# A change to a kernel

A Trainium2 kernel in Tile. Each change is traced through the code before it is run; then its result is given, and at the end why.

## The inputs

From the reference program:

~~~python
D_MODEL = 1024
BATCH = 1
SEQ = 2048
DEPTH = 1
CHUNK = 64
D_MLSTM = D_MODEL // 2
D_POOL = D_MODEL - D_MLSTM
N_HEADS = 4
HEAD_DIM = D_MLSTM // N_HEADS
CONV_WIDTH = 4
POOL_WINDOWS = (2, 4, 8, 16)
N_POOL_GROUPS = len(POOL_WINDOWS)
POOL_GROUP_DIM = D_POOL // N_POOL_GROUPS
N_EXPERT_GROUPS = 4
EXPERTS_PER_GROUP = 8
N_EXPERTS = N_EXPERT_GROUPS * EXPERTS_PER_GROUP
TOP_K = 2
D_EXPERT = D_MODEL // 2
MOE_BLOCK = 128
EPS = 1e-6
COL_U = 0
COL_V = COL_U + D_MLSTM
COL_O = COL_V + D_MLSTM
COL_I = COL_O + D_MLSTM
COL_F = COL_I + N_HEADS
COL_P = COL_F + N_HEADS
IN_COLS = COL_P + D_POOL
kernel_name = "hybrid_mlstm_pool_hmoe_block"
_drawn_inputs = setup_inputs
def setup_inputs(seed: int = 0) -> dict:
    key = jax.random.key(seed)
    ks = jax.random.split(key, 28)
    L = DEPTH
    def nrm(k, shape, scale):
        return jax.random.normal(k, shape, jnp.float32) * scale
    return {
        'x': nrm(ks[0], (BATCH, SEQ, D_MODEL), 1.0),
        'c': nrm(ks[1], (BATCH, D_MODEL), 1.0),
        'ada_w': nrm(ks[2], (L, D_MODEL, 6 * D_MODEL), D_MODEL ** -0.5),
        'ada_b': nrm(ks[3], (L, 6 * D_MODEL), 0.02),
        'norm1_g': 1.0 + nrm(ks[4], (L, D_MODEL), 0.02),
        'w_in': nrm(ks[5], (L, D_MODEL, IN_COLS), D_MODEL ** -0.5),
        'conv_w': nrm(ks[6], (L, CONV_WIDTH, D_MLSTM), CONV_WIDTH ** -0.5),
        'conv_b': nrm(ks[7], (L, D_MLSTM), 0.02),
        'w_q': nrm(ks[8], (L, N_HEADS, HEAD_DIM, HEAD_DIM), HEAD_DIM ** -0.5),
        'w_k': nrm(ks[9], (L, N_HEADS, HEAD_DIM, HEAD_DIM), HEAD_DIM ** -0.5),
        'b_igate': nrm(ks[10], (L, N_HEADS), 0.1),
        'b_fgate': jnp.linspace(3.0, 6.0, N_HEADS, dtype=jnp.float32)[None, :] + nrm(ks[11], (L, N_HEADS), 0.1),
        'mlstm_norm_g': 1.0 + nrm(ks[12], (L, D_MLSTM), 0.02),
        'mlstm_skip': 1.0 + nrm(ks[13], (L, D_MLSTM), 0.1),
        'w_pool': nrm(ks[14], (L, N_POOL_GROUPS, POOL_GROUP_DIM, POOL_GROUP_DIM), POOL_GROUP_DIM ** -0.5),
        'b_pool': nrm(ks[15], (L, D_POOL), 0.02),
        'pool_scale': 1.0 + nrm(ks[16], (L, D_POOL), 0.1),
        'w_out': nrm(ks[17], (L, D_MODEL, D_MODEL), D_MODEL ** -0.5),
        'norm2_g': 1.0 + nrm(ks[18], (L, D_MODEL), 0.02),
        'w_router_group': nrm(ks[19], (L, D_MODEL, N_EXPERT_GROUPS), D_MODEL ** -0.5),
        'b_router_group': nrm(ks[20], (L, N_EXPERT_GROUPS), 0.01),
        'w_router_expert': nrm(ks[21], (L, D_MODEL, N_EXPERTS), D_MODEL ** -0.5),
        'b_router_expert': nrm(ks[22], (L, N_EXPERTS), 0.01),
        'w_expert_gate': nrm(ks[23], (L, N_EXPERTS, D_MODEL, D_EXPERT), D_MODEL ** -0.5),
        'w_expert_up': nrm(ks[24], (L, N_EXPERTS, D_MODEL, D_EXPERT), D_MODEL ** -0.5),
        'w_expert_down': nrm(ks[25], (L, N_EXPERTS, D_EXPERT, D_MODEL), D_EXPERT ** -0.5),
        'final_g': 1.0 + nrm(ks[26], (D_MODEL,), 0.02),
    }
def setup_inputs(seed=0):
    import zlib
    import numpy as np
    out = dict(_drawn_inputs(seed))
    spreads = {}
    factors = {'b_igate': 200.0,
     'mlstm_norm_g': 3.791,
     'b_pool': 3.513,
     'b_router_group': 14.089,
     'b_router_expert': 15.047,
     'final_g': 21.64,
     'norm2_g': 2.682}
    for name, (base, spread) in spreads.items():
        noise = np.random.default_rng([zlib.crc32(name.encode()), seed]).standard_normal(out[name].shape)
        drawn = base * np.exp(spread * noise) if base else spread * noise
        out[name] = jnp.asarray(drawn.astype(out[name].dtype))
    for name, factor in factors.items():
        out[name] = (out[name] * factor).astype(out[name].dtype)
    return out
~~~

## The kernel

This version passes the check below. Parts that the changes do not touch are left out, as marked.

~~~python
from contextlib import ExitStack
import concourse.bass as bass
import concourse.tile as tile
from concourse import mybir
from concourse.bass import ds
from concourse._compat import with_exitstack
F32 = mybir.dt.float32
F32R = mybir.dt.float32r
BF16 = mybir.dt.bfloat16
I32 = mybir.dt.int32
AF = mybir.ActivationFunctionType
OP = mybir.AluOpType
AX = mybir.AxisListType
PSUM = bass.MemoryType.PSUM
DRAM = bass.MemoryType.DRAM
P = 128
T = 2048
D = 1024
# ... lines 19 to 21 left out
EPS = 1e-6
NE = 32
# ... lines 24 to 26 left out
KT = D // P
CH = 512
NT = CH // P
NC = T // CH
CAP = T
# ... lines 32 to 35 left out
NB = 3
SF = 2
SR = P // 2
# ... lines 39 to 41 left out
def row_ap(ap, n, parts=P):
    return bass.AP(tensor=ap.tensor, offset=ap.offset, ap=[[0, parts], [1, n]])
@with_exitstack
def body(ctx, tc, x, c, ada_w, ada_b, norm1_g, w_in, conv_w, conv_b, w_q, w_k, b_igate, b_fgate,
# ... lines 46 to 48 left out
    V, S, G, PE, SP = nc.vector, nc.scalar, nc.gpsimd, nc.tensor, nc.sync
    x2 = x.rearrange("b s d -> (b s) d")
    o2 = out.rearrange("b s d -> (b s) d")
    dram = ctx.enter_context(tc.tile_pool(name="dram", bufs=1, space=DRAM))
    acc = dram.tile([T, D], F32, name="acc")
    h2d = dram.tile([T, D], F32, name="h2d")
    table = dram.tile([NE * CAP, 2], F32, name="table")
    const = ctx.enter_context(tc.tile_pool(name="const", bufs=1))
    ident = const.tile([P, P], F32, name="ident")
    V.memset(ident, 1.0)
    G.affine_select(ident, ident, pattern=[[-1, P]], compare_op=OP.is_equal, fill=0.0, base=0, channel_multiplier=1)
    gfd = dram.tile([1, D], F32, name="gfd")
    mad = dram.tile([NC, NH, 2, NT, P], F32, name="mad")
    base_e = const.tile([P, NE], F32, name="base_e")
    G.iota(base_e, pattern=[[CAP, NE]], base=0, channel_multiplier=0, allow_small_or_imprecise_dtypes=True)
    carry = const.tile([P, NE], F32, name="carry")
    V.memset(carry, 0.0)
    slots = const.tile([P, NB, 2, NE], F32, name="slots")
    gts = [slots[:, b, 1, :] for b in range(NB)]
    gix = [const.tile([P, NE], I32, name=f"gix{b}") for b in range(NB)]
    six = [const.tile([P, NE], I32, name=f"six{b}") for b in range(NB)]
    lim = const.tile([P, NE], F32, name="lim")
    pay_l = const.tile([P, 2, 2, 2], F32, name="pay_l")
    si_l = const.tile([P, 2, 2], I32, name="si_l")
    place = const.tile([NE, NB, NE], F32, name="place")
# ... lines 74 to 80 stand in the diff
            G.iota(place[:, b, at], pattern=[[step, n]], base=first_rank, channel_multiplier=0,
                   allow_small_or_imprecise_dtypes=True)
    def full_at(q):
        return rank_at[q] < N_FULL
    def half_at(q):
        return N_FULL <= rank_at[q] < N_FULL + N_HALF
    def open_at(q):
        return q != NE - 1 and (rank_at[q] < OPEN_HALF or N_FULL + N_HALF <= rank_at[q] < OPEN_NONE or q < SF)
    ecol = const.tile([P, 1], F32, name="ecol")
    G.iota(ecol, pattern=[[0, 1]], base=0, channel_multiplier=1, allow_small_or_imprecise_dtypes=True)
    def indices(b, cols, pin=lambda i: i):
        tok = slots[:, b, 0, cols]
        pin(V.tensor_scalar(gix[b][:, cols], tok, float(T - 1), None, op0=OP.min))
        pin(V.tensor_copy(six[b][:, cols], tok))
    hx = ctx.enter_context(tc.tile_pool(name="hx", bufs=1))
# ... lines 96 to 99 left out
    def rsqrt(pool, v, shape, name, pin=lambda i: i):
        y = pool.tile(shape, F32, name=name)
        t = pool.tile(shape, F32, name=name + "_t")
        pin(V.tensor_scalar(y.bitcast(I32), v.bitcast(I32), -0.5, 1597463007.0, op0=OP.mult, op1=OP.add))
        for _ in range(3):
            pin(V.scalar_tensor_tensor(t, v, -0.5, y, op0=OP.mult, op1=OP.mult))
            pin(V.tensor_tensor(t, t, y, op=OP.mult))
            pin(V.scalar_tensor_tensor(y, t, 1.5, y, op0=OP.add, op1=OP.mult))
        return y
# ... lines 109 to 112 left out
    with ExitStack() as actx:
        ca = actx.enter_context(tc.tile_pool(name="ca", bufs=1))
        wk = actx.enter_context(tc.tile_pool(name="wk", bufs=2))
        small = actx.enter_context(tc.tile_pool(name="small", bufs=2))
# ... lines 117 to 134 left out
        S.dma_start(ab, bass.AP(tensor=ada_b.tensor, offset=ada_b.offset, ap=[[KT, P], [D, 2], [1, KT]]))
# ... lines 136 to 145 left out
        def ada_sum(six, a, slow=False):
            for j in range(KT):
                w = wk.tile([P, D], F32, name="adaw", tag="x1", bufs=NT)
                first(SP.dma_start(w, aw[:, j, six * D:(six + 1) * D]))
                sc = silc[:, j:j + 1]
                if slow:
                    S.activation(a if j == 0 else w, w, AF.Copy, scale=sc)
                    if j:
                        G.tensor_tensor(a, a, w, op=OP.add)
                elif j == 0:
# ... lines 156 to 159 left out
        def ada_col(six, dst, bias, g):
            a = wk.tile([P, D], F32, name="adaacc", tag="bcs", bufs=2)
            yield from ada_sum(six, a)
# ... lines 163 to 169 left out
        def ada_row(six, dst, g, slow=False):
            yield from ada_sum(six, dst, slow)
            for _ in range(6 if slow else 0):
                yield
            for hf in range(2):
                s = slice(hf * 512, hf * 512 + 512)
                b = wk.tile([P, 512], F32, name="adab", tag="xrh", bufs=3)
                SP.dma_start(b, row_ap(ada_b[0, six * D + hf * 512:six * D + hf * 512 + 512], 512))
# ... lines 178 to 213 left out
        hhs = [hx.tile([P, KT // 2, CH], F32R, name="hh", tag="h", bufs=4) for _ in range(2)]
        hls = [hx.tile([P, KT // 2, CH], F32R, name="hl", tag="h", bufs=4) for _ in range(2)]
# ... lines 216 to 236 left out
        def fetch(spec):
            kind, g, kh = spec
            ks = slice(kh * HK, (kh + 1) * HK)
            if kind == "w":
                raw = hx.tile([P, 2, 512], F32, name="wraw", tag=f"wraw{pos[0] % 2}")
                SP.dma_start(raw, w_out[0, kh * 2 * P:(kh + 1) * 2 * P, g * 512:g * 512 + 512]
                             .rearrange("(i p) n -> p i n", p=P))
            else:
                w = 264 if (kind, g) == ("v", 0) else 256
                raw = hx.tile([P, HK, w], F32, name="wraw", tag=f"wraw{pos[0] % 2}")
                c0 = cols_of[kind] + g * 256
                first(SP.dma_start(raw[:, :, 0:256], wi[:, ks, c0:c0 + 256]))
                if w == 264:
                    G.tensor_copy(raw[:, :, 256:264], wif[:, ks, :])
            raw_q.append(raw)
        def prepare():
            raw = raw_q.pop(0)
            hi = hx.tile(list(raw.shape), F32R, name="whi", tag="whi", bufs=2)
            lo = hx.tile(list(raw.shape), F32R, name="wlo", tag="wlo", bufs=2)
            for i in split(hi, lo, raw):
                first(i)
            unit_q.append((hi, lo))
# ... lines 259 to 319 left out
        def out_w(ch, hf, tiles, ss, need_y):
            cs = slice(hf * 512, hf * 512 + 512)
            t0, nt = tiles[0], len(tiles)
            tk = slice(t0 * P, (t0 + nt) * P)
            pb = [big([P, 512]) for _ in tiles]
            for n, kk in enumerate((2, 3, 0, 1)):
# ... lines 326 to 329 left out
                for i in range(2):
# ... lines 331 to 335 left out
                    ys.append((yh, yl))
# ... lines 337 to 346 left out
            for t in tiles:
                r = (ch * NT + t) * P
                xr = wk.tile([P, 512], F32, name="xrh", bufs=3)
                SP.dma_start(xr, x2[r:r + P, cs])
                if hf == 0:
                    x1s[ch, t] = wk.tile([P, D], F32, name="x1", bufs=NT)
                x1 = x1s[ch, t]
                V.tensor_tensor(x1[:, cs], pb[t - t0], gate_a[:, cs], op=OP.mult)
                (V if nt < NT or (hf and t % 2) else G).tensor_tensor(x1[:, cs], x1[:, cs], xr, op=OP.add)
                if hf:
                    SP.dma_start(acc[r:r + P, :], x1)
                junk = wk.tile([P, 512], BF16, name="junk2", tag="junk2", bufs=1)
                S.activation(junk, x1[:, cs], AF.Square, accum_out=ss[:, t:t + 1, hf:hf + 1])
            urgent.close()
        def make_hT(ch):
            ss = small.tile([P, NT], F32, name="ss1")
            xs = [xqs[ch, t] for t in range(NT)]
            for t in range(NT):
                junk = wk.tile([P, D], BF16, name="junk", tag="t2k", bufs=2)
                S.activation(junk, xs[t], AF.Square, accum_out=ss[:, t:t + 1])
            V.tensor_scalar(ss, ss, 1.0 / D, EPS, op0=OP.mult, op1=OP.add)
            rs = rsqrt(small, ss, [P, NT], "rs1")
# ... lines 369 to 575 left out
        def second(ch, ss2, tiles):
            t0, nt = tiles[0], len(tiles)
            last = ch == NC - 1 and tiles[-1] == NT - 1
            ss = small.tile([P, nt], F32, name="ss2s")
            V.tensor_tensor(ss, ss2[:, t0:t0 + nt, 0], ss2[:, t0:t0 + nt, 1], op=OP.add)
            V.tensor_scalar(ss, ss, 1.0 / D, EPS, op0=OP.mult, op1=OP.add)
            rs = rsqrt(small, ss, [P, nt], "rs2")
# ... lines 583 to 826 left out
        first(V.tensor_tensor(bps, bp, pscl, op=OP.mult))
# ... lines 828 to 839 left out
        G.affine_select(pen, pen, pattern=[[1, P]], compare_op=OP.is_ge, fill=1.0e30, base=0, channel_multiplier=-1)
        upper = ca.tile([P, P], BF16, name="upper")
        V.memset(upper, 1.0)
        G.affine_select(upper, upper, pattern=[[1, P]], compare_op=OP.is_gt, fill=0.0, base=0, channel_multiplier=-1)
# ... lines 844 to 848 left out
        G.iota(i32m, pattern=[[1, NE]], base=0, channel_multiplier=0, allow_small_or_imprecise_dtypes=True)
        i128 = ca.tile([P, P], F32, name="i128")
        G.iota(i128, pattern=[[1, P]], base=0, channel_multiplier=0, allow_small_or_imprecise_dtypes=True)
        iott = ca.tile([P, T // P], F32, name="iott")
        G.iota(iott, pattern=[[P, T // P]], base=0, channel_multiplier=1, allow_small_or_imprecise_dtypes=True)
# ... lines 854 to 859 left out
        first(V.memset(fill[:, :, 0:1], 2.0 * T))
# ... lines 861 to 865 left out
        for ch in range(NC):
            if ch:
                load_x(ch + 1)
            if ch == 0:
                ada = ada_rest()
                side.append(ada)
            else:
                side.append(second(ch - 1, ss2, range(NT)))
                if ch == NC - 1:
                    side.append(table_slots())
# ... lines 876 to 909 left out
            def need_y():
                finish(ml)
                if not done:
                    for _ in y_mul():
                        pass
                    done.append(1)
            done = []
            for tiles in groups(ch):
# ... lines 918 to 921 left out
                if ch == NC - 1:
                    side.append(second(ch, ss2, tiles))
# ... lines 924 to 926 left out
    def late_blocks(lp):
# ... lines 928 to 934 left out
        keep = tc.keep_in_program_order
        shut = [q for q in range(NE) if not open_at(q)]
        runs = []
        for q in shut:
            for r in runs:
                if half_at(q) == half_at(r[0]) and full_at(q) == full_at(r[0]) and (len(r) == 1 or q - r[-1] == r[1] - r[0]):
                    r.append(q)
                    break
            else:
                runs.append([q])
        runs = [(r, slice(r[0], r[-1] + 1, r[1] - r[0] if len(r) > 1 else 1)) for r in runs]
# ... lines 946 to 949 left out
        for b in range(1, CAP // P):
            for r, at in runs if b < NB else [(None, slice(0, NE))]:
                if r and b == 1 and full_at(r[0]):
                    continue
                least = P + SR if r and b == 1 and half_at(r[0]) else b * P
                keep(V.scalar_tensor_tensor(nb[:, at], cnts[0:1, at], float(least), nb[:, at], op0=OP.is_gt, op1=OP.add))
                yield
        keep(V.tensor_tensor_scan(inc, one, nb, 0.0, op0=OP.mult, op1=OP.add))
# ... lines 958 to 962 left out
        keep(V.tensor_reduce(ej, le, axis=AX.X, op=OP.add))
# ... lines 964 to 968 left out
        for r, at in runs:
            keep(V.memset(one[:, at], 2.0 if full_at(r[0]) else 1.0))
            yield
        keep(V.tensor_tensor(nb, nb, one, op=OP.add))
# ... lines 973 to 979 left out
        keep(V.tensor_reduce(jj, le, axis=AX.X, op=OP.add))
        yield
        keep(V.tensor_tensor(bj, bj, jj, op=OP.subtract))
# ... lines 983 to 991 left out
    with ExitStack() as mctx:
        cm = mctx.enter_context(tc.tile_pool(name="cm", reuse_waits="tile", bufs=1))
        wb = mctx.enter_context(tc.tile_pool(name="wb", reuse_waits="tile", bufs=2))
        ps = mctx.enter_context(tc.tile_pool(name="psm", reuse_waits="tile", bufs=2, space=PSUM))
        late = late_blocks(cm)
# ... lines 997 to 999 left out
        raws, units, xgs, loads = {}, {}, {}, []
        cnt_p = cm.tile([1, NE], I32, name="cnt_p")
        def load(e):
            if e >= NE:
                return
            if e < SF:
# ... lines 1006 to 1010 left out
            for m, src in enumerate((eg, eu)):
                for h in range(2):
                    raw = hx.tile([P, 4, 512], F32, name="eraw", tag="h", bufs=4)
                    loads.append(SP.dma_start(raw, src[:, h * 4:h * 4 + 4, :]))
                    raws[e, m, 2 * h], raws[e, m, 2 * h + 1] = raw[:, 0:2, :], raw[:, 2:4, :]
            for q in range(4):
                raw = hx.tile([P, 1, D], F32, name="eraw", tag="whi" if q < 2 else "wlo", bufs=2)
                loads.append(SP.dma_start(raw, ed[:, q:q + 1, :]))
                raws[e, 2, q] = raw
        keep = tc.keep_in_program_order
        on_pool = ((1, 1), (2, 1), (2, 3))
        def split_w(e, m, qs=range(4)):
# ... lines 1023 to 1025 left out
            for q in qs:
                bufs = 2 if m == 0 and q < 2 else 1
                hi = wb.tile([P, n, w], F32R, name="ehi", tag=f"ehi{m}{q}", bufs=bufs)
                lo = wb.tile([P, n, w], F32R, name="elo", tag=f"elo{m}{q}", bufs=bufs)
                i, j = split(hi, lo, raws[e, m, q], G if (m, q) in on_pool else V)
# ... lines 1031 to 1033 left out
        def gather(e, b, n=P):
            if e >= NE:
                return
            xg = xgs[e, 1] if b == 2 else hx.tile([P, D], F32, name="xg", tag=f"wraw{b}")
            keep(G.indirect_dma_start(out=xg[0:n], out_offset=None, in_=h2d[:, :], bounds_check=T - 1, oob_is_err=False,
                                      in_offset=bass.IndirectOffsetOnAxis(ap=gix[b][0:n, e:e + 1], axis=0)))
            xgs[e, b] = xg
        def gather_further(e):
            if e < NE and full_at(e):
                gather(e, 1)
            elif e < NE and half_at(e):
                gather(e, 1, SR)
        def x_t(e, b):
            xg = xgs[e, b]
            n = "" if b == 0 else "i"
            xh = wb.tile([P, KT, P], F32R, name="xh" + n, bufs=1)
            xl = wb.tile([P, KT, P], F32R, name="xl" + n, bufs=1)
            for q in range(2):
                p_ = ps.tile([P, 4, P], F32, name="pxt", tag="pxt", bufs=2)
                for j in range(4):
                    PE.transpose(p_[:, j, :], xg[:, q * 4 + j::KT], ident)
                s = slice(q * 4, q * 4 + 4)
                keep(S.activation(xh[:, s, :], p_, AF.Copy))
                keep(V.tensor_tensor(xl[:, s, :], p_, xh[:, s, :].bitcast(F32), op=OP.subtract))
            return xh, xl
# ... lines 1059 to 1062 left out
        class Block:
            def __init__(self, e, b, x):
                self.e, self.b, (self.xh, self.xl) = e, b, x
                self.pg = ps.tile([P, DE], F32, name="pg", bufs=1)
                self.a = wb.tile([P, DE], F32, name="act", bufs=1)
                self.ah = wb.tile([P, 4, P], F32R, name="ah", bufs=1)
                self.al = wb.tile([P, 4, P], F32R, name="al", bufs=1)
                self.pus, self.py, self.y = {}, {}, None
            def gate(self, k0=0, k1=KT):
                for k in range(k0, k1):
                    hi, lo = units[self.e, 0, k // 2]
                    mm3(self.pg, self.xh[:, k, :], self.xl[:, k, :], hi[:, k % 2, :], lo[:, k % 2, :], k == 0, k == KT - 1)
            def silu(self):
                keep(S.activation(self.a, self.pg, AF.Silu))
            def up(self, h, k0=0, k1=KT):
                if k0 == 0:
                    self.pus[h] = ps.tile([P, 256], F32, name="pu", bufs=2)
                cs = slice(h * 256, h * 256 + 256)
                for k in range(k0, k1):
                    hi, lo = units[self.e, 1, k // 2]
                    mm3(self.pus[h], self.xh[:, k, :], self.xl[:, k, :], hi[:, k % 2, cs], lo[:, k % 2, cs], k == 0,
                        k == KT - 1)
            def gated(self, h):
                cs = slice(h * 256, h * 256 + 256)
                keep(V.tensor_tensor(self.a[:, cs], self.a[:, cs], self.pus[h], op=OP.mult))
            def turn(self, h):
                p_ = ps.tile([P, 2, P], F32, name="pat", bufs=1)
                for j in range(2):
                    PE.transpose(p_[:, j, :], self.a[:, (2 * h + j) * P:(2 * h + j + 1) * P], ident)
                s = slice(2 * h, 2 * h + 2)
                keep(S.activation(self.ah[:, s, :], p_, AF.Copy))
                keep(V.tensor_tensor(self.al[:, s, :], p_, self.ah[:, s, :].bitcast(F32), op=OP.subtract))
            def down(self, k, hf):
                if hf not in self.py:
                    self.py[hf] = ps.tile([P, 512], F32, name=f"py{hf}", bufs=1)
                hi, lo = units[self.e, 2, k]
                cs = slice(hf * 512, hf * 512 + 512)
                mm3(self.py[hf], self.ah[:, k, :], self.al[:, k, :], hi[:, 0, cs], lo[:, 0, cs], k == 0, k == 3)
            def weigh(self, hf):
                if self.y is None:
                    self.y = wb.tile([P, D], F32, name="y", bufs=1)
                cs = slice(hf * 512, hf * 512 + 512)
                keep(V.scalar_tensor_tensor(self.y[:, cs], self.py[hf], gts[self.b][:, self.e:self.e + 1], gate_f[:, cs],
                                            op0=OP.mult, op1=OP.mult))
            def add(self):
                keep(G.indirect_dma_start(out=acc[:, :], in_=self.y, in_offset=None, bounds_check=T - 1, oob_is_err=False,
# ... lines 1109 to 1116 stand in the diff
                self.pus, self.py, self.as_ = {}, {}, None
# ... lines 1118 to 1124 stand in the diff
            def mm2(self, out_, a, bh, bl, first, last):
                PE.matmul(out_, a, bh, start=first, stop=False)
                PE.matmul(out_, a, bl, start=False, stop=last)
            def added(self, out_, p_):
                keep(S.activation(out_, p_[SR:P, :], AF.Copy))
                keep(V.tensor_tensor(out_, p_[0:SR, :], out_, op=OP.add))
            def gate(self):
                self.pg = ps.tile([P, DE], F32, name="pgs", tag="py0", bufs=1)
                for k in range(KT):
                    hi, lo = units[self.e, 0, k // 2]
                    self.mm2(self.pg, self.xs[:, k, :], hi[:, k % 2, :], lo[:, k % 2, :], k == 0, k == KT - 1)
            def silu(self):
                for h in range(2):
                    cs = slice(h * 256, h * 256 + 256)
                    self.added(self.a[:, cs], self.pg[:, cs])
                for h in range(2):
                    cs = slice(h * 256, h * 256 + 256)
                    keep(S.activation(self.a[:, cs], self.a[:, cs], AF.Silu))
            def up(self, h, k0=0, k1=KT):
                if k0 == 0:
                    self.pus[h] = ps.tile([P, 256], F32, name="pu", bufs=2)
                cs = slice(h * 256, h * 256 + 256)
                for k in range(k0, k1):
                    hi, lo = units[self.e, 1, k // 2]
                    self.mm2(self.pus[h], self.xs[:, k, :], hi[:, k % 2, cs], lo[:, k % 2, cs], k == 0, k == KT - 1)
            def gated(self, h):
                cs = slice(h * 256, h * 256 + 256)
                t_ = self.y[:, cs]
                self.added(t_, self.pus[h])
                keep(V.tensor_tensor(self.a[:, cs], self.a[:, cs], t_, op=OP.mult))
            def turn(self, h):
                if self.as_ is None:
                    self.as_ = wb.tile([P, 4, P], F32R, name="ahl", tag="ah", bufs=1) if self.within else \
                        hx.tile([P, 4, P], F32R, name="ahl", tag="wraw1")
                p_ = ps.tile([P, 2, SR], F32, name="pas", tag="pat", bufs=1)
                for j in range(2):
                    PE.transpose(p_[:, j, :], self.a[:, (2 * h + j) * P:(2 * h + j + 1) * P], ident[0:SR, 0:SR])
                s = slice(2 * h, 2 * h + 2)
                keep(S.activation(self.as_[:, s, 0:SR], p_, AF.Copy))
                keep(V.tensor_tensor(self.as_[:, s, SR:P], p_, self.as_[:, s, 0:SR].bitcast(F32), op=OP.subtract))
            def down(self, k, hf):
                if hf not in self.py:
                    self.py[hf] = ps.tile([P, 512], F32, name="pys", tag=f"py{hf}", bufs=1)
                hi, lo = units[self.e, 2, k]
                cs = slice(hf * 512, hf * 512 + 512)
                self.mm2(self.py[hf], self.as_[:, k, :], hi[:, 0, cs], lo[:, 0, cs], k == 0, k == 3)
# ... lines 1171 to 1177 stand in the diff
                                          out_offset=bass.IndirectOffsetOnAxis(ap=self.at[0:SR, self.e:self.e + 1], axis=0),
                                          compute_op=OP.add))
        def core(e, b, x, after=lambda m: None):
            A = Block(e, b, x)
            A.gate()
            A.silu()
            after("silu")
            A.up(0)
            A.gated(0)
            after("up0")
            A.up(1, 0, KT // 2)
            A.turn(0)
            A.up(1, KT // 2, KT)
            A.gated(1)
            after("up1")
            for hf in range(2):
                A.down(0, hf)
            A.turn(1)
            after("turn")
            for hf in range(2):
                A.down(1, hf)
            after("down")
            for k in (2, 3):
                for hf in range(2):
                    A.down(k, hf)
# ... lines 1203 to 1210 stand in the diff
            H.silu()
            H.up(0)
            H.gated(0)
            H.up(1, 0, KT // 2)
            H.turn(0)
            H.up(1, KT // 2, KT)
            H.gated(1)
            H.down(0, 0)
            H.down(0, 1)
            H.down(1, 0)
            H.turn(1)
            H.down(1, 1)
            for hf in range(2):
                for k in (2, 3):
                    H.down(k, hf)
                H.weigh(hf)
# ... lines 1227 to 1233 stand in the diff
            A.gate(KT // 2, KT)
            A.silu()
            H.gate()
            after("silu")
            A.up(0)
            A.gated(0)
            H.silu()
            A.up(1)
            A.gated(1)
            after("up0")
            H.up(0, 0, KT // 2)
            A.turn(0)
            H.up(0, KT // 2, KT)
            H.gated(0)
            A.turn(1)
            H.up(1)
            H.gated(1)
            after("up1")
            for k in range(4):
                A.down(k, 0)
            H.turn(0)
            A.weigh(0)
            after("turn")
            for k in range(2):
                A.down(k, 1)
            H.turn(1)
            for k in (2, 3):
                A.down(k, 1)
            A.weigh(1)
            A.add()
            after("down")
            for hf in range(2):
                for k in range(4):
                    H.down(k, hf)
                H.weigh(hf)
            H.add()
        dyn = slice(SF, NE)
        of_order = {}
        def rank():
            t_ = wb.tile([NE, 4 + NB, NE], F32, name="key", tag="xli", bufs=1)
            key, eye, gt, col, pl = t_[:, 0, :], t_[:, 1, :], t_[:, 2, :], t_[:, 3, :], t_[:, 4:, :]
            cb = wb.tile([NE, P], F32, name="cntb", tag="xhi", bufs=1)
            one = ident[0:NE, 0:NE]
            keep(V.scalar_tensor_tensor(key, carry[0:NE, :], float(NE * T), base_e[0:NE, :], op0=OP.mult, op1=OP.subtract))
            keep(V.tensor_scalar(key[:, 0:SF], base_e[0:NE, 0:SF], -1.0, -float(NE * T), op0=OP.mult, op1=OP.add))
            keep(V.tensor_tensor(eye, key, one, op=OP.mult))
            keep(V.tensor_reduce(col[:, 0:1], eye, axis=AX.X, op=OP.add))
            keep(V.tensor_scalar(gt, key, col[:, 0:1], None, op0=OP.is_gt))
            keep(V.tensor_reduce(col[:, 1:2], gt, axis=AX.X, op=OP.add))
            keep(V.tensor_scalar(pl, place, col[:, 1:2], None, op0=OP.is_equal))
            keep(V.tensor_tensor(eye, carry[0:NE, :], one, op=OP.mult))
            keep(V.tensor_reduce(col[:, 2:3], eye, axis=AX.X, op=OP.add))
# ... lines 1286 to 1294 left out
        def placed():
# ... lines 1296 to 1299 left out
            for b in range(NB):
                r = slice(b * NE, (b + 1) * NE)
                keep(V.tensor_scalar(trow[r, :], p_[r, 1, 0:1], float(CAP // P), float(b), op0=OP.mult, op1=OP.add))
        trow = cm.tile([NB * NE, 1], I32, name="trow")
        def fetch_slots():
            tb = hx.tile([NB * NE, 2 * P], F32, name="tb", tag="wraw0")
            keep(G.indirect_dma_start(out=tb, out_offset=None, in_=table.rearrange("(r p) k -> r (p k)", p=P),
                                      in_offset=bass.IndirectOffsetOnAxis(ap=trow, axis=0)))
            of_order["tb"] = tb
        def turn_slots():
            tb = of_order["tb"]
            tp = ps.tile([P, 2, NB * NE], F32, name="ptb", tag="pat", bufs=1)
            for i in range(2):
                PE.transpose(tp[:, i, :], tb[:, i::2], ident[:NB * NE, :NB * NE])
# ... lines 1314 to 1318 left out
        six_h = cm.tile([P, NE], I32, name="six_h")
        def place_further():
            for b in range(1, NB):
                indices(b, dyn, keep)
            keep(V.tensor_scalar(lim[:, dyn], cnts[:, dyn], float(P + SR), 2.0 * T, op0=OP.is_gt, op1=OP.mult))
            keep(V.tensor_tensor(six_h[:, dyn], lim[:, dyn], slots[:, 1, 0, dyn], op=OP.add))
        fg, rows_ = [], []
        def fetch_rows(t_):
            r = len(rows_) * P
            SP.dma_start(t_, acc[r:r + P, :])
            rows_.append(t_)
        def squares(xs):
            ss = cm.tile([P, len(xs)], F32, name="ssf", bufs=2)
            for i, x_ in enumerate(xs):
                jf = hx.tile([P, D], BF16, name="jf", tag="wraw0")
                keep(S.activation(jf, x_, AF.Square, accum_out=ss[:, i:i + 1]))
            return ss
        def roots(ss, n):
            keep(V.tensor_scalar(ss, ss, 1.0 / D, EPS, op0=OP.mult, op1=OP.add))
            return rsqrt(cm, ss, [P, n], "rsf", keep)
        def scaled(x_, rs, i):
            keep(V.scalar_tensor_tensor(x_, x_, rs[:, i:i + 1], fg[0], op0=OP.mult, op1=OP.mult))
        def norm_rows(i, parts=(0, 1, 2)):
            xs = rows_[i:i + 4]
            if 0 in parts:
                sums_of[i] = squares(xs)
            if 1 in parts:
                roots_of[i] = roots(sums_of[i], 4)
            for j in ((0, 1) if 1 in parts else ()) + ((2, 3) if 2 in parts else ()):
# ... lines 1348 to 1372 stand in the diff
                SP.dma_start(fg[0], row_ap(final_g, D))
                for q in range(2):
                    for part in ("ehi", "elo"):
                        fetch_rows(wb.tile([P, D], F32, name="xf", tag=f"{part}0{q}", bufs=2))
                for _ in range(4):
# ... lines 1378 to 1392 stand in the diff
        gather(0, 0)
        split_w(0, 0, (0, 1))
        x0 = x_t(0, 0)
        gather(1, 0)
        for _ in last_scatter[0]:
            pass
        for e in range(NE):
            if e == 1:
                turn_slots()
                place_slots()
                gather(SF, 0)
            split_w(e, 0, (2, 3))
            if e < SF:
                gather(e, 1)
            elif not open_at(e):
# ... lines 1408 to 1411 left out
            def own(m, e=e):
                if m == "silu":
                    split_w(e, 2, (0, 1))
                elif m == "up0":
                    split_w(e, 2, (3, 2) if half_at(e) else (2,))
                elif m == "up1" and not half_at(e):
                    split_w(e, 2, (3,))
            def following(m, e=e, nxt=nxt):
                if m == "up1":
                    split_w(e + 1, 0, (0,))
                elif m == "turn":
                    if e == 0:
                        placed()
                    if e + 1 < NE:
                        nxt.append(x_t(e + 1, 0))
                    if e + 2 != SF:
                        gather(e + 2, 0)
                    if e:
                        next(late, None)
                elif m == "down":
                    split_w(e + 1, 0, (1,))
                if e == 0:
                    order_first(m)
# ... lines 1435 to 1441 stand in the diff
            def order_first(m):
                if m == "silu":
                    rank()
                elif m == "up1":
                    ranked()
                elif m == "down":
                    fetch_slots()
            if full_at(e):
                x1 = []
                def first_then(m, own=own, e=e, x1=x1):
# ... lines 1452 to 1459 stand in the diff
                core(e, 0, x0, both)
            if open_at(e):
                with ExitStack() as after_loads:
                    after_loads.enter_context(tc.issue_after(loads[-1].ins))
                    lds, (cnt,) = nc.values_load_multi_w_load_instructions(
                        (cnt_i if e < SF else cnt_p)[0:1, e:e + 1], min_val=0, max_val=CAP, bass_reorder=False)
                for i in lds:
# ... lines 1467 to 1474 stand in the diff
                        third()
                if full_at(e):
                    with tc.If(cnt > 2 * P):
                        third()
                elif half_at(e):
                    with tc.If(cnt > P + SR):
                        gather(e, 1)
                        second_and_third()
                else:
                    with tc.If(cnt > P):
                        if e >= SF:
                            gather(e, 1)
# ... lines 1487 to 1503 stand in the diff
    with tc.If(n_late > 0):
        with ExitStack() as lctx:
            lb = lctx.enter_context(tc.tile_pool(name="lb", bufs=1))
            lw = lctx.enter_context(tc.tile_pool(name="lw", bufs=2))
            ps = lctx.enter_context(tc.tile_pool(name="psl", bufs=1, space=PSUM))
            gate_l = lb.tile([P, D], F32, name="gate_l")
            SP.dma_start(gate_l, bass.AP(tensor=gfd.tensor, offset=gfd.offset, ap=[[0, P], [1, D]]))
            wgr = w_eg[0].rearrange("e (p j) n -> e p (j n)", j=KT)
            wur = w_eu[0].rearrange("e (p j) n -> e p (j n)", j=KT)
            wdr = w_ed[0].rearrange("e (p j) n -> e p (j n)", j=4)
            tbl = table.rearrange("(e b p) k -> (e b) p k", b=CAP // P, p=P)
            with tc.For_i(0, n_late, 1) as j:
# ... lines 1516 to 1525 left out
                V.tensor_scalar(tf, sl[:, 0:1], float(T - 1), None, op0=OP.min)
                V.tensor_copy(gi, tf)
                xg = lb.tile([P, D], F32, name="lxg")
                G.indirect_dma_start(out=xg, out_offset=None, in_=h2d[:, :],
                                     in_offset=bass.IndirectOffsetOnAxis(ap=gi[:, 0:1], axis=0))
                xh = lb.tile([P, KT, P], F32R, name="lxh")
                xl = lb.tile([P, KT, P], F32R, name="lxl")
                for q in range(2):
                    p_ = ps.tile([P, 4, P], F32, name="lpx")
                    for i in range(4):
                        PE.transpose(p_[:, i, :], xg[:, q * 4 + i::KT], ident)
                    s = slice(q * 4, q * 4 + 4)
                    S.activation(xh[:, s, :], p_, AF.Copy)
                    V.tensor_tensor(xl[:, s, :], p_, xh[:, s, :].bitcast(F32), op=OP.subtract)
# ... lines 1540 to 1547 left out
                for m, src in enumerate((wgr, wur)):
                    for k in range(KT):
                        hi, lo = part(src, k, 512)
                        PE.matmul(pgu[m], xh[:, k, :], hi, start=k == 0, stop=False)
                        PE.matmul(pgu[m], xh[:, k, :], lo, start=False, stop=False)
                        PE.matmul(pgu[m], xl[:, k, :], hi, start=False, stop=k == KT - 1)
# ... lines 1554 to 1557 left out
                for i in range(4):
                    PE.transpose(p_[:, i, :], a[:, i::4], ident)
# ... lines 1560 to 1564 left out
                for hf in range(2):
                    cs = slice(hf * 512, hf * 512 + 512)
# ... lines 1567 to 1572 left out
                    V.scalar_tensor_tensor(y[:, cs], py, sl[:, 1:2], gate_l[:, cs], op0=OP.mult, op1=OP.mult)
                G.indirect_dma_start(out=acc[:, :], out_offset=bass.IndirectOffsetOnAxis(ap=si[:, 0:1], axis=0),
                                     in_=y, in_offset=None, bounds_check=T - 1, oob_is_err=False,
                                     compute_op=OP.add)
        with ExitStack() as fctx:
            fp = fctx.enter_context(tc.tile_pool(name="fp", reuse_waits="tile", bufs=3))
            fg = fp.tile([P, D], F32, name="fg", bufs=1)
            S.dma_start(fg, row_ap(final_g, D))
            for t0 in range(0, T // P, 2):
                n = 2
                xt_ = fp.tile([P, n, D], F32, name="xf", bufs=4)
                SP.dma_start(xt_, acc[t0 * P:(t0 + n) * P, :].rearrange("(a p) d -> p a d", p=P))
                ss = fp.tile([P, n], F32, name="ssf")
                for i in range(n):
                    jf = fp.tile([P, D], BF16, name="jf", bufs=2)
                    S.activation(jf, xt_[:, i, :], AF.Square, accum_out=ss[:, i:i + 1])
                V.tensor_scalar(ss, ss, 1.0 / D, EPS, op0=OP.mult, op1=OP.add)
                rs = rsqrt(fp, ss, [P, n], "rsf")
                for i in range(n):
                    V.scalar_tensor_tensor(xt_[:, i, :], xt_[:, i, :], rs[:, i:i + 1], fg, op0=OP.mult, op1=OP.mult)
                S.dma_start(o2[t0 * P:(t0 + n) * P, :].rearrange("(a p) d -> p a d", p=P), xt_)
# ... lines 1594 to 1598 left out
def kernel(**inputs):
# ... lines 1600 to 1606 left out
    for name in _INS:
        a = _np.ascontiguousarray(inputs[name])
        arrays[f"in_{name}_dram"] = a
        args.append(nc.dram_tensor(f"in_{name}_dram", a.shape, _mybir.dt.from_np(a.dtype), kind="ExternalInput").ap())
    for i, (shape, dtype) in enumerate(_OUTS):
        dt = _mybir.dt.from_np(_np.dtype(dtype))
        args.append(nc.dram_tensor(f"out_{i}_dram", shape, dt, kind="ExternalOutput").ap())
# ... lines 1614 to 1617 left out
~~~

## The check

Each version is built for the chip and then run in the instruction-level simulator with its race detector on. The run must end, and the outputs must be finite and agree with the reference within bounds. A version can fail by a data race, a semaphore race, a deadlock, NaN or inf, wrong values, a read of memory that it has not written, or a refusal by the build. The simulator fills memory that was never written with NaN and refuses most reads of bytes that still belong to an earlier tile. Tile gives a tile its slot at its first write; tiles of one tag take their slots in the order in which the code first writes them, while other ready work may be reordered; a deadlock over slots is found when the kernel is built.

## Change 1, to the kernel above

~~~diff
--- before.py
+++ after.py
@@ -74,7 +74,8 @@
     n_dyn = NE - SF
     rank_at = [n_dyn + i for i in range(SF)] + [0] * n_dyn
     for at, n, first_rank, step in ((slice(0, SF), SF, n_dyn, 1), (slice(SF, NE, 2), n_dyn // 2, n_dyn // 2, 1),
-                                    (slice(SF + 1, NE, 4), (n_dyn + 2) // 4, 0, 1),
+                                    (slice(SF + 1, SF + 14, 4), 4, 0, 1), (slice(SF + 17, NE - 1, 4), 3, 5, 1),
+                                    (slice(NE - 1, NE), 1, 4, 1),
                                     (slice(SF + 3, NE, 4), n_dyn // 4, n_dyn // 2 - 1, -1)):
         rank_at[at] = [first_rank + step * i for i in range(n)]
         for b in range(NB):
@@ -1109,8 +1110,8 @@
                                           out_offset=bass.IndirectOffsetOnAxis(ap=six[self.b][:, self.e:self.e + 1], axis=0),
                                           compute_op=OP.add))
         class Half:
-            def __init__(self, e, at, within):
-                self.e, self.at, self.within = e, at, within
+            def __init__(self, e, b, at, within):
+                self.e, self.b, self.at, self.within = e, b, at, within
                 self.xs = wb.tile([P, KT, P], F32R, name="xs", tag="xhi", bufs=1)
                 self.y = wb.tile([SR, D], F32, name="ys", tag="xli", bufs=1)
                 self.a = self.y[:, 512:1024]
@@ -1118,7 +1119,7 @@
             def turn_x(self, i):
                 p_ = ps.tile([P, 4, SR], F32, name="pxs", tag="pxt", bufs=2)
                 for j in range(4):
-                    PE.transpose(p_[:, j, :], xgs[self.e, 1][0:SR, i * 4 + j::KT], ident[0:SR, 0:SR])
+                    PE.transpose(p_[:, j, :], xgs[self.e, self.b][0:SR, i * 4 + j::KT], ident[0:SR, 0:SR])
                 s = slice(i * 4, i * 4 + 4)
                 keep(S.activation(self.xs[:, s, 0:SR], p_, AF.Copy))
                 keep(V.tensor_tensor(self.xs[:, s, SR:P], p_, self.xs[:, s, 0:SR].bitcast(F32), op=OP.subtract))
@@ -1171,7 +1172,7 @@
             def weigh(self, hf):
                 cs = slice(hf * 512, hf * 512 + 512)
                 self.added(self.y[:, cs], self.py[hf])
-                keep(V.scalar_tensor_tensor(self.y[:, cs], self.y[:, cs], gts[1][0:SR, self.e:self.e + 1],
+                keep(V.scalar_tensor_tensor(self.y[:, cs], self.y[:, cs], gts[self.b][0:SR, self.e:self.e + 1],
                                             gate_f[0:SR, cs], op0=OP.mult, op1=OP.mult))
             def add(self):
                 keep(G.indirect_dma_start(out=acc[:, :], in_=self.y, in_offset=None, bounds_check=T - 1, oob_is_err=False,
@@ -1203,8 +1204,9 @@
             for hf in range(2):
                 A.weigh(hf)
             A.add()
-        def half_core(e):
-            H = Half(e, six[1], True)
+            return A.y
+        def half_core(e, b):
+            H = Half(e, b, six[b], True)
             for i in range(2):
                 H.turn_x(i)
             H.gate()
@@ -1227,7 +1229,7 @@
             H.add()
         def joint_core(e, x, after):
             A = Block(e, 0, x)
-            H = Half(e, six_h, False)
+            H = Half(e, 1, six_h, False)
             A.gate(0, KT // 2)
             for i in range(2):
                 H.turn_x(i)
@@ -1348,25 +1350,22 @@
                 scaled(xs[j], roots_of[i], j)
                 SP.dma_start(o2[(i + j) * P:(i + j + 1) * P, :], xs[j])
         sums_of, roots_of = {}, {}
-        again = {}
-        def fetch_again(b, n=P):
+        again, last_y = {}, []
+        def fetch_again(b):
             q = NE - 1
-            x_ = again[b] = wb.tile([P, D], F32, name="xa", tag=("xh", "y")[b], bufs=1)
-            keep(G.indirect_dma_start(out=x_[0:n], out_offset=None, in_=acc[:, :], bounds_check=T - 1, oob_is_err=False,
-                                      in_offset=bass.IndirectOffsetOnAxis(ap=gix[b][0:n, q:q + 1], axis=0)))
-        def norm_again(b, n=P):
+            x_ = again[b] = wb.tile([P, D], F32, name="xa", tag=("xh", "xl")[b], bufs=1)
+            keep(G.indirect_dma_start(out=x_, out_offset=None, in_=acc[:, :], bounds_check=T - 1, oob_is_err=False,
+                                      in_offset=bass.IndirectOffsetOnAxis(ap=gix[b][:, q:q + 1], axis=0)))
+        def norm_again(b):
+            x_ = again[b]
+            keep(V.tensor_tensor(x_, x_, last_y[b], op=OP.add))
+            scaled(x_, roots(squares([x_]), 1), 0)
+        def store_again(b):
             q = NE - 1
-            x_ = again[b]
-            ss = cm.tile([P, 1], F32, name="ssa", bufs=2)
-            jf = hx.tile([P, D], BF16, name="jf", tag="wraw0")
-            keep(S.activation(jf[0:n], x_[0:n], AF.Square, accum_out=ss[0:n]))
-            keep(V.tensor_scalar(ss[0:n], ss[0:n], 1.0 / D, EPS, op0=OP.mult, op1=OP.add))
-            rs = rsqrt(cm, ss[0:n], [n, 1], "rsa", keep)
-            keep(V.scalar_tensor_tensor(x_[0:n], x_[0:n], rs, fg[0][0:n], op0=OP.mult, op1=OP.mult))
-            keep(G.indirect_dma_start(out=o2, out_offset=bass.IndirectOffsetOnAxis(ap=six[b][0:n, q:q + 1], axis=0),
-                                      in_=x_[0:n], in_offset=None, bounds_check=T - 1, oob_is_err=False))
-        def last_hook(m):
-            if m == "silu":
+            keep(G.indirect_dma_start(out=o2, out_offset=bass.IndirectOffsetOnAxis(ap=six[b][:, q:q + 1], axis=0),
+                                      in_=again[b], in_offset=None, bounds_check=T - 1, oob_is_err=False))
+        def last_hook(b, m):
+            if (b, m) == (0, "silu"):
                 for _ in late:
                     pass
                 fg.append(cm.tile([P, D], F32, name="fg", tag="lle"))
@@ -1378,15 +1377,26 @@
                     t_ = hx.tile([P, 2, D], F32, name="xf", tag="h", bufs=4)
                     for i in range(2):
                         fetch_rows(t_[:, i, :])
-            elif m == "up1":
+            elif (b, m) == (0, "up1"):
                 for tag in ("whi", "wlo"):
                     for _ in range(2):
                         fetch_rows(hx.tile([P, D], F32, name="xf", tag=tag, bufs=2))
+                for i in range(2):
+                    fetch_again(i)
+            elif (b, m) == (0, "down"):
                 norm_rows(0, (0, 1))
-            elif m == "turn":
+            elif (b, m) == (1, "silu"):
                 norm_rows(0, (2,))
-            elif m == "down":
                 norm_rows(4, (0,))
+            elif (b, m) == (1, "up0"):
+                norm_rows(4, (1, 2))
+            elif (b, m) == (1, "up1"):
+                norm_rows(8, (0,))
+            elif (b, m) == (1, "turn"):
+                norm_rows(8, (1,))
+            elif (b, m) == (1, "down"):
+                norm_rows(8, (2,))
+                norm_again(0)
         load(0)
         gate_f = cm.tile([P, D], F32, name="gate_f")
         SP.dma_start(gate_f, bass.AP(tensor=gfd.tensor, offset=gfd.offset, ap=[[0, P], [1, D]]))
@@ -1435,7 +1445,7 @@
                 elif e == 1 and m == "up0":
                     place_further()
                 if e == NE - 1:
-                    last_hook(m)
+                    last_hook(1, m)
             def both(m, own=own, following=following):
                 own(m)
                 following(m)
@@ -1452,8 +1462,12 @@
                     own(m)
                     if m == "turn":
                         x1.append(x_t(e, 1))
-                core(e, 0, x0, first_then)
-                core(e, 1, x1[0], following)
+                    if m == "down" and open_at(e):
+                        gather(e, 2)
+                    if e == NE - 1:
+                        last_hook(0, m)
+                last_y[:] = [core(e, 0, x0, first_then)]
+                last_y.append(core(e, 1, x1[0], following))
             elif half_at(e):
                 joint_core(e, x0, both)
             else:
@@ -1467,8 +1481,12 @@
                     if i.ins.engine != mybir.EngineType.SP:
                         keep(i)
                 def third(e=e):
-                    gather(e, 2)
-                    core(e, 2, x_t(e, 2))
+                    if not full_at(e):
+                        gather(e, 2)
+                    with tc.If(cnt > 2 * P + SR) as more:
+                        core(e, 2, x_t(e, 2))
+                    with more.Else():
+                        half_core(e, 2)
                 def second_and_third(e=e):
                     core(e, 1, x_t(e, 1))
                     with tc.If(cnt > 2 * P):
@@ -1487,17 +1505,15 @@
                         with tc.If(cnt > P + SR) as more:
                             second_and_third()
                         with more.Else():
-                            half_core(e)
+                            half_core(e, 1)
             if e >= SF and open_at(e):
                 gather_further(e + 1)
             x0 = nxt[0] if nxt else None
-        fetch_again(0)
-        fetch_again(1, SR)
-        norm_rows(4, (1, 2))
-        norm_rows(8)
-        norm_rows(12)
-        norm_again(0)
-        norm_again(1, SR)
+        norm_rows(12, (0, 1))
+        norm_again(1)
+        norm_rows(12, (2,))
+        for b in range(2):
+            store_again(b)
         for _ in late:
             pass
     n_late = nc.values_load(lst[0:1, 2 * NE:2 * NE + 1], min_val=0, max_val=NE)
~~~

### Trace

1. The diff, hunk by hunk.
 - `rank_at`/`place`: the odd experts' ranks are cut into three slices, and expert 31 moves from rank 7 to rank 4.
 - `Half`: takes `b`, which indexes `xgs` and `gts`.
 - `core` returns `A.y`; `half_core(e, b)`; `joint_core` passes 1.
 - `fetch_again`: tags "xh" and "xl". `norm_again`: adds `last_y[b]`, then uses `squares` and `roots` (tags "ssf", "rsf", "rsf_t", "wraw0"). `store_again` is split off.
 - `last_hook(b, m)`: the row norms are spread over two cores of expert 31.
 - `first_then`: early `gather(e, 2)`, hook, `last_y`.
 - `third`: If/Else over `core(e, 2)` and `half_core(e, 2)`.
 - Tail: `norm_rows(12, (0, 1))`, `norm_again(1)`, `norm_rows(12, (2,))`, stores.

2. Ranks. `n_dyn` = 30. `slice(3, 16, 4)` gives 3, 7, 11, 15 with ranks 0 to 3. `slice(19, 31, 4)` gives 19, 23, 27 with ranks 5 to 7. Expert 31 gets 4. `slice(5, 32, 4)` gives seven experts with ranks 14 down to 8. Evens from 2 hold 15 to 29. Every rank occurs once. `N_FULL` stands in left-out lines. The tail needs `full_at(31)`, that is `N_FULL` of at least 5, which the printed lines do not settle.

3. Is the early `gather(e, 2)` safe? It writes `xgs[e, 1]`, the "wraw1" tile. `x1.append(x_t(e, 1))` reads that tile at "turn", and the gather comes at "down", so the read is traced first and the write waits for it. Rows are defined, because `gix` is clamped to T-1. Inside the If, `x_t(e, 2)` or `turn_x` then reads `xgs[e, 2]`, the same tile. The next "wraw1" user is traced after the Ifs. For experts that are not full, `third` still gathers itself. This holds.

4. `half_core(e, 2)` with a count in 257 to 320: rows 0 to 63 of block 2 carry every token. `six[2]`, `gts[2][0:SR]` and `xgs[e, 2][0:SR]` all name block 2. Its tags "xhi", "xli", "py0", "pat" and "ah" are those it used before, and `more.Else()` directly follows its If.

5. Expert 31's raws. At (0, "silu") `own` splits m=2 q 0 and 1, at "up0" q 2, at "up1" q 3. `first_then` calls `own(m)` before `last_hook(0, m)`, so all four "whi"/"wlo" raws have been read when the four `fetch_rows` take those tags. Row count: 4 + 8 + 4 = 16 tiles, matching T/P. No reader is left behind.

6. `fetch_again` at (0, "up1"). Tags "xh" and "xl" have one slot each, held by `x_t(31, 0)`. The last readers are the matmuls of `A.up(1, KT // 2, KT)`, traced before `after("up1")`. Each tile is 4096 bytes per partition, as before. The gather reads `acc` before either add of expert 31; its own contribution is then added in SBUF, once per token. The later scatter is ordered behind this read by Tile's tracking of `acc`.

7. `last_y` and tag "y" (one slot). Core 0's `y` is read by its scatter and by `norm_again(0)`. That call sits in core 1's "down" hook, and core 1 first writes its own `y` in `A.weigh(0)`, after the hook. `last_y[:] = [...]` has been executed by then. So the first `y` can be released in time.

8. Tag "rsf". `rsqrt` does `y = pool.tile(shape, F32, name=name)` with no `bufs`, from `cm`, whose `bufs=1`. Here an unnamed tag follows the name (the "xrh" tile made by name shares with `tag="xrh"`). So all `roots` results share one slot. Walk the lifetimes:
 - (0, "down"): `norm_rows(0, (0, 1))` writes rsf for rows 0. (1, "silu"): `norm_rows(0, (2,))` reads it last.
 - (1, "up0"): `norm_rows(4, (1, 2))` writes and finishes.
 - (1, "turn"): `norm_rows(8, (1,))` writes. (1, "down"): part 2 finishes it, then `norm_again(0)` writes and reads its own. No overlap so far.

9. The tail. `norm_rows(12, (0, 1))` writes rsf for rows 12 and, by `((0, 1) if 1 in parts else ())`, scales j = 0 and 1 only. `norm_again(1)` then calls `roots(squares([x_]), 1)`, whose first instruction writing a new "rsf" tile is the `tensor_scalar` on `y.bitcast(I32)`. That tile needs the only slot. The slot is held by `roots_of[12]`, which `norm_rows(12, (2,))` still reads for j = 2 and 3, after `norm_again(1)`.

10. Can the scheduler run those two scalings first? `scaled` is `keep(V.scalar_tensor_tensor(...))`, and `roots` passes `keep` as `pin`, so both sit on VectorE in program order: the new rsf write precedes the scalings. The write waits for the release, the release waits for the scalings, and the scalings wait behind the write. The cycle is closed on every schedule. Removed code matters here: the old `norm_again` used its own name "rsa", and the old tail ran `norm_rows(12)` whole before it.

11. Does "ssf" save or worsen this? It has `bufs=2`, and the sums of rows 12 are last read in `roots`, so it is harmless. `rsf_t` is last read inside `rsqrt`, hence free. "wraw0" `jf` tiles have no later reader.

12. Remaining: `store_again` writes `o2` by indirect DMA after the last `norm_rows` stores are traced, so the overlap on `o2` is ordered by Tile. Padded rows fall out by `bounds_check`. No other fault appears.

13. Weighing: the one-slot "rsf" cycle in the tail is independent of data and of schedule, and would be met when the kernel is built. The hidden `N_FULL` is a lesser uncertainty. The forecast is a deadlock over slots.

Verdict before the run: it deadlocks (chance of passing: 5 in 100).

### Result

The version deadlocked.

~~~text
DeadlockException: Deadlock detected!
Tile rsf_22288 (needed by I-22290, InstTensorScalarPtr from kernel.py::104) is waiting for a slot of tag 'rsf' (without tag= or offset=, a tile's tag is its name) of pool 'cm' (bufs=1); all of that tag's slots are held by rsf_22267.
If the tiles on a line above must be live at the same time, raise bufs= for their tag or give some of them another tag.
  line 1630, in kernel: with _tile.TileContext(nc) as tc:
~~~

## Trying a fix

Steps 8 to 10 found it: `rsf_22267` is `roots_of[12]`, still owed to the scalings of j = 2 and 3, and `rsf_22288` is the result that `norm_again(1)` wants in the single slot of 'rsf'. A separate name for the repeated rows' roots supplies another slot and keeps the interleaved tail.

~~~diff
--- before.py
+++ after.py
@@ -1336,7 +1336,7 @@
                 keep(S.activation(jf, x_, AF.Square, accum_out=ss[:, i:i + 1]))
             return ss
-        def roots(ss, n):
+        def roots(ss, n, name="rsf"):
             keep(V.tensor_scalar(ss, ss, 1.0 / D, EPS, op0=OP.mult, op1=OP.add))
-            return rsqrt(cm, ss, [P, n], "rsf", keep)
+            return rsqrt(cm, ss, [P, n], name, keep)
         def scaled(x_, rs, i):
             keep(V.scalar_tensor_tensor(x_, x_, rs[:, i:i + 1], fg[0], op0=OP.mult, op1=OP.mult))
@@ -1360,5 +1360,5 @@
             x_ = again[b]
             keep(V.tensor_tensor(x_, x_, last_y[b], op=OP.add))
-            scaled(x_, roots(squares([x_]), 1), 0)
+            scaled(x_, roots(squares([x_]), 1, "rsa"), 0)
         def store_again(b):
             q = NE - 1
~~~

`norm_again(1)` no longer asks for the slot of `roots_of[12]`, and the two "rsa" results follow one another, the first read before the second is written. The pool `cm` gains "rsa" and "rsa_t", which the kernel before the change also held, beside two "ssa" slots now gone, so space should suffice. What remains is a fault hidden behind the deadlock, with the unseen `N_FULL` and the early reads of `acc` as the chief doubts. Chance of passing: 85 in 100.

The patched version passed the check.

The run confirms that the separate name removes the cycle, and that the patched version passes the whole check; it was not run on a chip. For the check the patch cures the fault. It keeps the interleaved tail and gives up only the room in `cm` for "rsa" and "rsa_t". Tracing `norm_rows(12, (2,))` before `norm_again(1)` would be another place to mend, untested here.

## Why change 1 failed

A tile made without `tag=` or `offset=` takes its name as tag, as the message says, so all results of `roots` draw on one slot of `cm`. With one slot, the last read of a result has to come, in kept program order, before the next result's first write. Before the change, `norm_again` used its own name "rsa", and the tail ran `norm_rows(12)` whole before it; either one was enough.

On a chip. The build stops while the instructions are being ordered, so no program exists and nothing reaches a chip.

The trace in hindsight. Steps 8 to 10 decided it, and they hold: the message confirms the name-as-tag reading and the single slot. The patched version leaves the tail order, the "xh"/"xl" tiles and `last_y` as they are, so the orders in steps 6 and 7 passed in the simulator. It also keeps the early `gather(e, 2)` and `half_core(e, 2)`. The value of `OPEN_HALF` is left out and the counts that the check met are not shown, so the early gather of step 3, the reads of its tile inside the Ifs and the branch of step 4 may not have run.

Step 2 left `N_FULL` open because its line is left out; the patched version keeps the ranks and passes. The body of `keep_in_program_order` is not printed, so step 10 rests on its name.

To carry over. When a change splits a helper into parts and puts another call between them, check each tile that lives from one part to the next: if the call between first writes another tile of the same tag, no slot of that tag is free or can be freed before that write, and the held tile's last read is ordered behind that write, the build finds a cycle.
